# A change to a kernel

A Trainium2 kernel in raw Bass. Each change is traced through the code before it is run; then its result is given, and at the end why.

## The inputs

From the reference program:

~~~python
D_MODEL = 1024
BATCH = 1
SEQ = 256
DEPTH = 2
CTX_LEN = 256
GRID_W = 64
POOL_WIDTH = 512
POOL_WINDOWS = (2, 4, 8, 16)
POOL_GROUPS = len(POOL_WINDOWS)
POOL_GC = POOL_WIDTH // POOL_GROUPS
N_HEADS = 4
HEAD_DIM = 64
V_DIM = 2 * HEAD_DIM
QK_WIDTH = N_HEADS * 2 * HEAD_DIM
ATTN_WIDTH = N_HEADS * V_DIM
MIX_WIDTH = POOL_WIDTH + ATTN_WIDTH
IN_WIDTH = POOL_WIDTH + 2 * QK_WIDTH + ATTN_WIDTH
ROT_AXIS = HEAD_DIM // 2
ROPE_BASE = 10000.0
D_FF = 4 * D_MODEL
Q_BLOCK = 128
N_ADA = 6
EPS = 1e-6
N_EVEN = (DEPTH + 1) // 2
N_ODD = DEPTH // 2
A_HEADS = 8
A_HEAD_DIM = 64
A_WIDTH = A_HEADS * A_HEAD_DIM
MOBA_BLOCK = 256
MOBA_TOPK = 3
Q_CHUNK = 64
ROPE_THETA = 10000.0
B_HEADS = 8
B_HEAD_K = 32
B_HEAD_V = 64
B_KEY_WIDTH = B_HEADS * B_HEAD_K
B_VAL_WIDTH = B_HEADS * B_HEAD_V
GLA_GATE_RANK = 16
GLA_GATE_NORM = 16.0
GLA_CHUNK = 64
MIX_WIDTH_2 = A_WIDTH + B_VAL_WIDTH
EVEN_PROJ = 3 * A_WIDTH + 2 * B_KEY_WIDTH + B_VAL_WIDTH + GLA_GATE_RANK + B_VAL_WIDTH
def setup_inputs(seed=0):
    out = dict(first_inputs(seed))
    for name, value in second_inputs(seed + 1).items():
        if name != "x":
            out[name + "_2"] = value
    return out
def setup_inputs(seed=0):
    import zlib
    import numpy as np
    out = dict(_drawn_inputs(seed))
    spreads = {}
    factors = {'g_mix': 3.302,
     'lam_q2': 2.757,
     'lam_k2': 3.224,
     'g_subln': 4.524,
     'ffn_norm_g_2': 5.909,
     'final_norm_g_2': 22.885,
     'ev_gla_norm_g_2': 3.064,
     'od_b_a_2': 200.0,
     'od_b_x_2': 200.0,
     'od_w_in_2': 26.432,
     'od_conv_w_2': 27.096,
     'od_conv_b_2': 64.0,
     'od_w_a_2': 64.0,
     'od_w_x_2': 64.0,
     'od_lambda_2': 64.0,
     'od_w_out_2': 26.504,
     'ffn_conv_b_2': 3.389}
    for name, (base, spread) in spreads.items():
        noise = np.random.default_rng([zlib.crc32(name.encode()), seed]).standard_normal(out[name].shape)
        drawn = base * np.exp(spread * noise) if base else spread * noise
        out[name] = __import__('jax').numpy.asarray(drawn.astype(out[name].dtype))
    for name, factor in factors.items():
        out[name] = (out[name] * factor).astype(out[name].dtype)
    return out
~~~

## The kernel

This version passes the check below. Parts that the changes do not touch are left out, as marked.

~~~python
import concourse.bass as bass
from concourse import mybir
from contextlib import ExitStack
import math
import numpy as np
F32 = mybir.dt.float32
F32R = mybir.dt.float32r
I32 = mybir.dt.int32
ALU = mybir.AluOpType
ACT = mybir.ActivationFunctionType
AX_X = mybir.AxisListType.X
P = 128
D = 1024
KT = D // P
SEQ = 256
# ... lines 16 to 24 left out
N_OD, N_RG, N_ODOUT = 140, 145, 150
N_GATE = [144, 147, 148, 149]
# ... lines 27 to 34 left out
VEC = {}
V_COLS = 0
# ... lines 37 to 44 left out
    VEC[_name] = V_COLS
# ... lines 46 to 48 left out
class Steps:
    def __init__(self, eng, sem):
        self.eng, self.sem, self.n, self.loop = eng, sem, 0, None
    def step(self, ins):
        ins.then_inc(self.sem, 1)
        self.n += 1
        return ins
    def join(self):
        self.eng.wait_ge(self.sem, self.n if self.loop is None else self.loop[0] * self.loop[1] + self.n)
# ... lines 58 to 64 left out
def build_program(nc, w_stream, w_ada, x_in, vec_in, cst_in, pool_mats, gla_masks, gla_sums, w_pool, w_gk, w_gk2,
                  out):
    ctx = ExitStack()
    with ctx:
# ... lines 69 to 94 left out
        vec = place("vec", [P, V_COLS])
# ... lines 96 to 100 left out
        small = place("small", [P, 112])
        assert top[0] <= nc.sbuf_usable_end, top[0]
        KB = 1024
# ... lines 104 to 133 left out
        xr = place("xr", [P, KT, SEQ], at=r_base + 8 * KB)
        rg_r = place("rg_r", [P, KT, SEQ], at=r_base + 16 * KB)
        rg_i = place("rg_i", [P, KT, SEQ], at=r_base + 24 * KB)
# ... lines 137 to 162 left out
        rg_t = place("rg_t", [P, KT, SEQ], at=g_base + 24 * KB)
        ps = ctx.enter_context(nc.psum_tensor("ps", [P, 8, 512], F32))
# ... lines 165 to 167 left out
        hi_ready, lo_ready, gemm_done, psum_free = sem("hi_ready"), sem("lo_ready"), sem("gemm_done"), sem("psum_free")
        half_hi, half_lo, half_used = sem("half_hi"), sem("half_lo"), sem("half_used")
# ... lines 170 to 211 left out
        lam_e, lam_c, sig_r, sig_i, rg_exp, rg_s, rg_sqrt, rg_y, rg_yhi, rg_ylo, rg_log = (
            sem("lam_e"), sem("lam_c"), sem("sig_r"), sem("sig_i"), sem("rg_exp"), sem("rg_s"), sem("rg_sqrt"),
            sem("rg_y"), sem("rg_yhi"), sem("rg_ylo"), sem("rg_log"))
        out_ready, stored = sem("out_ready"), sem("stored")
        eps_set = sem("eps_set")
        act_step, dve_step = sem("act_step"), sem("dve_step")
        def V(name, i=0, n=1):
            return vec[:, VEC[name] + i:VEC[name] + i + n]
# ... lines 220 to 224 left out
        def bcl(ap, n):
            return ap.rearrange("p (m o) -> p m o", o=1).broadcast_to([ap.shape[0], ap.shape[1], n])
        S_EPS, S_STD, S_RS, S_MAX, S_Z, S_R, S_NLAM, S_GS = 0, 1, 5, 9, 25, 33, 41, 43
        S_SQRT, S_LE, S_LAMP, S_OSS, S_OSTD, S_ORS = 45, 49, 53, 64, 80, 96
        def sm(c, n=1):
            return small[:, c:c + n]
        S2 = place("small2", [P, 64])
# ... lines 232 to 259 left out
        def _(sp):
# ... lines 261 to 263 left out
            sp.dma_start(vec[:, :], vec_in).then_inc(vec_in_s, 16)
# ... lines 265 to 272 left out
            for n in range(4, 8):
                sp.wait_ge(lo_ready, n - 3)
                sp.dma_start(w_raw[:, n % 4, :], w_stream[n]).then_inc(raw_in[n % 4], 16)
            with sp.Fori(2, N_CHUNKS // 4) as it:
                for r in range(4):
                    sp.wait_ge(lo_ready, it * 4 + (r - 3))
                    sp.dma_start(w_raw[:, r, :], w_stream[bass.ds(it * 4 + r, 1)].rearrange("a p n -> p (a n)"))\
                        .then_inc(raw_in[r], 16)
            for n in range(N_CHUNKS // 4 * 4, N_CHUNKS):
                sp.wait_ge(lo_ready, n - 3)
# ... lines 283 to 288 left out
        def _(pool):
            pool.memset(sm(S_EPS), EPS).then_inc(eps_set, 1)
# ... lines 291 to 314 left out
            pool.wait_ge(psum_free, N_WIN[1])
# ... lines 316 to 319 left out
            for j in (1, 2):
# ... lines 321 to 323 left out
                nc.gpsimd.tensor_tensor(acc2[:, :, :], acc2[:, :, :], sq[:, j % 2, :, :], ALU.add).then_inc(sq_used, 1)
            pool.wait_ge(sq_used, 14)
            nc.gpsimd.tensor_tensor(acc2[:, 0, :], acc2[:, 0, :], acc2[:, 1, :], ALU.add).then_inc(sq_used, 1)
            pool.wait_ge(psum_free, N_EV)
# ... lines 328 to 341 left out
            for j in range(4):
                t = slice(2 * j, 2 * j + 2)
                pool.wait_ge(x_final, j + 1)
                PT(x[:, t, 0:SEQ], x[:, t, 0:SEQ], bcl(V("g_final", 2 * j, 2), SEQ), ALU.mult).then_inc(x_final, 1)
# ... lines 346 to 356 left out
            for c in range(4):
                pool.wait_ge(xc_hi, c + 1)
                t = slice(2 * c, 2 * c + 2)
                PT(xr_lo[:, t, :], xr[:, t, :], xr_hi[:, t, :].bitcast(F32), ALU.subtract).then_inc(g_ready, 2)
            ffn_products(1)
        @block.tensor
        def _(pe):
# ... lines 364 to 366 left out
            def start_chunk(n, at, free=None):
                pe.wait_ge(half_lo, at(n + 1))
                if isinstance(free, tuple):
                    pe.wait_ge(*free)
                elif n >= 2 and free != 0:
                    pe.wait_ge(psum_free, at(n - 1 if free is None else free))
            def gemm_f(n, hi, lo, cols, ready, at=same, bank=None, free=None, middle=None, late=None):
                start_chunk(n, at, free)
                s = n % 2
                bank = 2 * s if bank is None else bank
                for k in range(KT):
                    if k == KT // 2:
                        pe.wait_ge(lo_ready, at(n + 1))
# ... lines 380 to 393 left out
                last.then_inc(gemm_done, 1)
            def gemm_f_pair(n, hi, lo, cols, ready, at=same, free=(None, None), early=KT - 2,
                            middle=None, after=None):
                def part(n, ks, c=None):
                    s = n % 2
                    for k in ks:
                        if k == KT // 2:
                            pe.wait_ge(lo_ready, at(n + 1))
# ... lines 402 to 419 left out
                for c in range(2):
                    part(n + c, range(early, KT)).then_inc(gemm_done, 1)
            def gemm_1(n, middle, bank, free):
                start_chunk(n, same, free)
                pe.wait_ge(lo_ready, n + 1)
# ... lines 425 to 436 left out
                last.then_inc(gemm_done, 1)
# ... lines 438 to 441 left out
            def gemm_t(n, tiles, ready=None, bank=None, free=None, middle=None):
# ... lines 443 to 446 left out
                bank = 2 * s if bank is None else bank
                for i in range(tiles):
                    o = ps[:, bank + i // 2, (i % 2) * CH:(i % 2 + 1) * CH]
                    t = slice(i * P, (i + 1) * P)
                    for k in range(KT):
                        if i == 0 and k == KT // 2:
                            pe.wait_ge(lo_ready, n + 1)
# ... lines 454 to 460 left out
                last.then_inc(gemm_done, 1)
# ... lines 462 to 605 left out
            mm(ps[:, 0, 0:4], ones, small[:, S_LAMP:S_LAMP + 4], start=True, stop=True).then_inc(lam_sum, 1)
# ... lines 607 to 612 left out
            for k in range(KT):
                pe.wait_ge(h_ready, k + 1)
                for n in range(2):
                    if k == 0:
                        pe.wait_ge(half_lo, n + 1)
                    if k == KT // 2:
                        pe.wait_ge(lo_ready, n + 1)
# ... lines 620 to 627 left out
                    if k == KT - 1:
                        last.then_inc(gemm_done, 1)
                if k in (0, 1, 3):
                    first_group((1, 2, None, 3)[k])
            for l in range(2):
                n0 = N_WIN[l]
                hr = (h_ready, H0[f"win{l}"])
                for c in range(8):
                    n = n0 + c
                    bank, free = (2 * (n % 3), n - 2) if l == 0 else (None, None)
# ... lines 638 to 650 left out
                pe.wait_ge(psum_free, n0 + 8)
# ... lines 652 to 794 left out
            for c in range(12):
# ... lines 796 to 807 left out
                elif c in EV_TOKENS:
                    gemm_t(n, 2, bank=ev_bank(c), free=free, middle=lambda: ev_slot(2 * c))
# ... lines 810 to 812 left out
            def ev_out(c, ks):
                n = N_EVOUT + c
                s = n % 2
                for k in ks:
                    if k == 0:
                        pe.wait_ge(half_lo, n + 1)
                    if k == KT // 2:
                        pe.wait_ge(lo_ready, n + 1)
# ... lines 821 to 828 left out
                    if k == KT - 1:
                        last.then_inc(gemm_done, 1)
# ... lines 831 to 836 left out
            moba("V", 3)
# ... lines 838 to 853 left out
                        n = N_FFN[l] + 12 * third + c
                        if c == 0 and third == 0:
                            gemm_f(n, h_hi, h_lo, slice(0, SEQ), (h_ready, H0[f"ffn{l}"]), **norm_inside(5 + 2 * l))
                        elif c < 8:
                            gemm_f(n, h_hi, h_lo, slice(0, SEQ), None)
                        elif c == 8:
                            gemm_f_pair(n, g_hi, g_lo, slice(0, SEQ), (g_ready, G0[f"ffn{l}"] + 8 * third))
                        elif c > 9:
                            gemm_f(n, g_hi, g_lo, slice(0, SEQ), None)
            ffn(0)
            for n in range(N_OD, N_RG):
                if n == N_OD:
                    gemm_f(n, h_hi, h_lo, slice(0, SEQ), (h_ready, H0["od"]), **norm_inside(6))
                else:
# ... lines 868 to 878 stand in the diff
                        o = ps[:, 4 * (1 - w) + b, m * SEQ:(m + 1) * SEQ]
                        for kk in range(2):
                            k = 2 * b + kk
                            wh, wl = w_hi[:, s, k, m * P:(m + 1) * P], w_lo[:, s, k, m * P:(m + 1) * P]
                            mm(o, wh, xr_hi[:, k, :], start=(kk == 0), stop=False)
                            mm(o, wh, xr_lo[:, k, :], start=False, stop=False)
                            last = mm(o, wl, xr_hi[:, k, :], start=False, stop=(kk == 1))
# ... lines 886 to 892 stand in the diff
            gemm_f_pair(N_ODOUT, xr_hi, xr_lo, slice(0, SEQ), (rg_ylo, 0), early=KT // 2)
            for c in (2, 3):
                gemm_f(N_ODOUT + c, xr_hi, xr_lo, slice(0, SEQ), None)
            ffn(1)
            norm(8)
        @block.scalar
        def _(act):
            A = nc.scalar.activation
            own = Steps(act, act_step)
            def same(n):
                return n
            def split_hi(n, at=same, it=None, per=0, parts=(0, 1)):
                if n >= N_CHUNKS:
                    return
                w = 16 * (n // 4 + 1)
                for part in parts:
                    if part == 0:
                        act.wait_ge(raw_in[n % 4], w if it is None else it * (per * 4) + w)
                    if n >= 2:
                        act.wait_ge((half_used, gemm_done)[part], at(n - 1))
                    k = slice(part * KT // 2, (part + 1) * KT // 2)
                    A(w_hi[:, n % 2, k, :].rearrange("p k n -> p (k n)"), w_raw[:, n % 4, k.start * CH:k.stop * CH], ACT.Copy)\
                        .then_inc((half_hi, hi_ready)[part], 1)
            def squares(k, j, n=None):
                w = NORMS[k][3]
                if n is not None:
                    act.wait_ge(psum_free, n + 1)
                if j == 3:
                    act.wait_ge(sq_used, 3 * k + 1)
                dst = acc2[:, :, 0:w] if j == 0 else sq[:, j % 2, :, 0:w]
                if NORMS[k][0] == "raw2":
                    for i in range(2):
                        A(dst[:, i, 0:SEQ], x[:, 2 * j + i, 0:SEQ], ACT.Square, scale=V("g_final", 2 * j + i))
                    A(dst[:, :, SEQ:ALLT], x[:, 2 * j:2 * j + 2, 0:SEQ], ACT.Square).then_inc(sq_done, 1)
                    return
                A(dst, x[:, 2 * j:2 * j + 2, 0:w], ACT.Square).then_inc(sq_done, 1)
            def raw_hi(k, j):
                if k == 4 and j == 0:
                    act.wait_ge(gg_ready, 1)
                for t in (2 * j, 2 * j + 1):
                    A(h_hi[:, t, 0:SEQ], x[:, t, 0:SEQ], ACT.Copy, scale=raw_gain(k, t)).then_inc(norm_hi, 1)
# ... lines 934 to 937 left out
            def norm_root(k):
                w = NORMS[k][3]
                A(sm(S_SQRT), sm(S_EPS), ACT.Sqrt)
                if NORMS[k][0] == "raw2":
                    act.wait_ge(mean2, 1)
                    A(small[:, S_STD:S_STD + 4], S2[:, S2_M:S2_M + 4], ACT.Sqrt).then_inc(std_ready, 1)
                    return
                act.wait_ge(ss_done, k + 1)
                A(small[:, S_STD:S_STD + w // P], ps[:, 4, 0:w // P], ACT.Sqrt, bias=sm(S_EPS), scale=1.0 / D)\
# ... lines 947 to 975 left out
            def attention(units, u0, q0, l):
                def exponentials(i):
# ... lines 978 to 981 left out
                    for a in range(2):
                        last = A(prob[:, u % 2, a, 0:w], ps[:, 2 + 2 * (u % 3) + a, 0:w], ACT.Exp,
                                 bias=sm(S_MAX + 2 * (u % 4) + a), scale=0.125, accum_out=sm(S_Z + 2 * (u % 2) + a))
# ... lines 985 to 997 left out
                def out_hi(q):
                    act.wait_ge(oT_done, q + 1)
                    qt = units[4 * (q - q0)][0]
                    A(h_hi[:, 4:8, qt * P:(qt + 1) * P], ps[:, 4 + q - q0, :].rearrange("p (h t) -> p h t", h=4), ACT.Copy,
                      scale=small[:, S_GS + l:S_GS + l + 1]).then_inc(ohi_ready, 1)
# ... lines 1003 to 1027 left out
            A(c_win[:, :, C_ZERO:C_ZERO + 2], V("c", 0, 16).rearrange("p (k s) -> p k s", s=2), ACT.Silu).then_inc(c_ready, 1)
# ... lines 1029 to 1033 left out
            A(sm(S_LE, 4), ps[:, 0, 0:4], ACT.Exp).then_inc(lam_exp, 1)
            A(S2[:, 0:8], V("lam_od", 0, 8), ACT.Abs).then_inc(lam_e, 1)
            act.wait_ge(lam_e, 1)
            A(S2[:, 0:8], S2[:, 0:8], ACT.Exp, scale=-1.0).then_inc(lam_e, 1)
# ... lines 1038 to 1052 left out
            for l in range(2):
# ... lines 1054 to 1068 left out
                def quarter(it, q):
                    def at(n):
                        return n + per * q if it is None else it * per + n
                    for c in range(8):
# ... lines 1073 to 1081 left out
                        if c < 4:
                            up = 16 * l + 4 * q + c + 1 if it is None else it * 4 + (16 * l + c + 1)
                            act.wait_ge(gemm_done, at(n + 1))
# ... lines 1085 to 1123 left out
            def decays(lv):
# ... lines 1125 to 1127 left out
                A(dec[:, lv % 2, :, :].rearrange("p g t -> p (g t)"), ps[:, 6, :], ACT.Exp, scale=1.0 / 16).then_inc(l_dec, 1)
# ... lines 1129 to 1157 left out
            def gla_hi(half):
                act.wait_ge(b_oT, half + 1)
                for i in range(2):
                    last = A(h_hi[:, 2 + 2 * half + i, SEQ:ALLT], ps[:, 4 + half, i * SEQ:(i + 1) * SEQ], ACT.Copy,
                             scale=V("g_gla", 2 * half + i))
# ... lines 1163 to 1165 left out
            for c in range(12):
                n = N_EV + c
                if c == 1:
# ... lines 1169 to 1172 left out
                    A(gl_e[:, :], gl_e[:, :], ACT.Exp, scale=-1.0).then_inc(e_ready, 1)
                    act.wait_ge(e_ready, 2)
                    A(gl_e[:, :], gl_e[:, :], ACT.Ln, bias=1.0).then_inc(l_ready, 1)
# ... lines 1176 to 1183 left out
                if c in EV_ROPE:
                    act.wait_ge(gemm_done, n + 1)
# ... lines 1186 to 1191 left out
                elif c in EV_TOKENS:
                    act.wait_ge(gemm_done, n + 1)
                    dst, c0 = {4: (bv, 0), 5: (bv, 1), 6: (av, 0), 9: (av, 1), 10: (bgate, 0), 11: (bgate, 1)}[c]
# ... lines 1195 to 1204 left out
            for c in range(4):
                split_hi(N_EVOUT + c + 2, parts=(0,))
                if c < 3:
                    split_hi(N_EVOUT + c + 2, parts=(1,))
                squares(5, c, N_EVOUT + c)
                raw_hi(5, c)
            def ffn(l):
                k = 5 + 2 * l
                split_hi(N_FFN[l] + 1, parts=(1,))
                norm_root(k)
                for third in range(3):
# ... lines 1216 to 1222 left out
                    for c in range(12):
                        n = N_FFN[l] + 12 * third + c
                        ends = third == 2 and c >= 8
                        split_hi(n + 2, parts=(0,))
# ... lines 1227 to 1232 left out
                        if not (ends and c == 11):
                            split_hi(n + 2, parts=(1,))
                        if c in (2, 4, 6):
                            product_hi(c // 2 - 1)
                        if c < 8:
                            act.wait_ge(psum_free, n + 1)
                            for m in range(2):
                                o = 64 * third + 32 * (c % 2) + 2 * (c // 2) + m
                                last = A(conv_y[:, c % 2, m, :], ffn_s[:, m, :], ACT.Identity, scale=V(f"ffn{l}", o + 16),
                                         bias=V(f"ffn{l}", o + 24))
# ... lines 1243 to 1247 left out
            ffn(0)
            split_hi(N_OD + 1, parts=(1,))
            norm_root(6)
            for c in range(4):
                n = N_OD + c
                split_hi(n + 2, parts=(0,))
                if c == 0:
                    rstd_copy(6)
                split_hi(n + 2, parts=(1,))
                act.wait_ge(psum_free, n + 1)
                for m in range(2):
                    t = 2 * c + m
                    last = A(xr[:, t, :], od_s[:, m, :], ACT.Identity, scale=V("od_w", 24 + t), bias=V("od_b", t))
# ... lines 1261 to 1288 stand in the diff
                A(g, g, ACT.Gelu_apprx_tanh).then_inc(gate_act, 1)
            gelu(0, N_GATE[1])
            split_hi(N_GATE[2] + 2)
            gelu(1, N_GATE[2])
            split_hi(N_GATE[3] + 2, parts=(0,))
            gelu(2, N_GATE[3])
            split_hi(N_GATE[3] + 2, parts=(1,))
            for c in range(4):
                split_hi(N_ODOUT + c + 2, parts=(0,))
                if c < 3:
                    split_hi(N_ODOUT + c + 2, parts=(1,))
                squares(7, c, N_ODOUT + c)
                raw_hi(7, c)
            ffn(1)
            norm_root(8)
        @block.vector
        def _(dve):
            TT, TS, STT, CP = nc.vector.tensor_tensor, nc.vector.tensor_scalar, nc.vector.scalar_tensor_tensor, nc.vector.tensor_copy
# ... lines 1307 to 1309 left out
            def split_lo(n, at=same, parts=(0, 1)):
                if n >= N_CHUNKS:
                    return
                for part in parts:
                    dve.wait_ge((half_hi, hi_ready)[part], at(n + 1))
                    k = slice(part * KT // 2, (part + 1) * KT // 2)
                    TT(w_lo[:, n % 2, k, :].rearrange("p k n -> p (k n)"), w_raw[:, n % 4, k.start * CH:k.stop * CH],
                       w_hi[:, n % 2, k, :].rearrange("p k n -> p (k n)").bitcast(F32), ALU.subtract)\
                        .then_inc((half_lo, lo_ready)[part], 1)
            def add_squares(k, j):
# ... lines 1320 to 1325 left out
                TT(acc2[:, :, 0:w], acc2[:, :, 0:w], sq[:, j % 2, :, 0:w], ALU.add).then_inc(sq_used, 1)
                if j == 2:
                    dve.wait_ge(sq_used, 3 * k + 2)
                    TT(acc2[:, 0, 0:w], acc2[:, 0, 0:w], acc2[:, 1, 0:w], ALU.add).then_inc(sq_used, 1)
            def norm_diagonal(k):
                nt = NORMS[k][3] // P
                dve.wait_ge(std_ready, k + 1)
                own.step(nc.vector.reciprocal(small[:, S_RS:S_RS + nt], small[:, S_STD:S_STD + nt]))
                own.join()
                TT(diag[:, 0:nt, :], bc(ident, nt), bcl(small[:, S_RS:S_RS + nt], P), ALU.mult).then_inc(diag_ready, 1)
            def raw_lo(k, j):
                for t in (2 * j, 2 * j + 1):
                    dve.wait_ge(norm_hi, KT * H_NORM[k] + t + 1)
                    STT(h_lo[:, t, 0:SEQ], x[:, t, 0:SEQ], raw_gain(k, t), h_hi[:, t, 0:SEQ].bitcast(F32), ALU.mult, ALU.subtract)\
# ... lines 1340 to 1345 left out
            def norm_apply(k, rows_at=None, rows_done=None):
                mode, p1, p2, w = NORMS[k]
                dve.wait_ge(rbc_ready, k + 1)
                if mode == "out":
                    for t in range(KT):
                        STT(y_out[:, t, 0:w], x[:, t, 0:w], V(p1, t), ps[:, 5, 0:w], ALU.mult, ALU.mult).then_inc(out_ready, 1)
# ... lines 1352 to 1373 left out
            def ada_rows(done):
                dve.wait_ge(ada_done, done)
                CP(rows[:, :], ps[:, 7, 0:CH]).then_inc(rows_ready, 1)
            def ada_columns(l, group, n, tile0, it=None, part=None):
                dve.wait_ge(col_done, group - 1 if it is None else it + (group - 1))
                dst = ada[:, l, tile0:tile0 + 2 * n, :] if it is None else ada[:, l, bass.ds(it * 2 * n + tile0, 2 * n), :]
                b0 = VEC[f"b_ada{l}"] + tile0
                bias = vec[:, b0:b0 + 2 * n] if it is None else vec[:, bass.ds(it * 2 * n + b0, 2 * n)]
# ... lines 1382 to 1406 left out
            def rope_add(dst, c, tmp, n):
                dve.wait_ge(psum_free, n + 1)
# ... lines 1409 to 1418 left out
            def attention(units, u0, q0, l):
                def maxima(i):
# ... lines 1421 to 1425 left out
                    TS(small[:, c:c + 2], small[:, c:c + 2], -0.125, None, ALU.mult).then_inc(nmax, 1)
# ... lines 1427 to 1445 left out
                def normed(q):
# ... lines 1447 to 1449 left out
                    TT(o_n[:, q % 2, :].rearrange("p (h d) -> p h d", h=4), o_raw[:, q - q0, :].rearrange("p (h d) -> p h d", h=4),
                       bcl(small[:, c:c + 4], P), ALU.mult).then_inc(on_ready, 1)
# ... lines 1452 to 1485 left out
            def gated(n, tile0, l, part, at=same):
                dve.wait_ge(gemm_done, at(n + 1))
# ... lines 1488 to 1493 left out
                last.then_inc(psum_free, 1)
            def added(n, tile0, at=same, freed=1):
                dve.wait_ge(gemm_done, at(n + 1))
                t = slice(tile0, tile0 + 2)
                TT(x[:, t, 0:SEQ], ps[:, 2 * (n % 2):2 * (n % 2) + 2, 0:SEQ], x[:, t, 0:SEQ], ALU.add).then_inc(psum_free, freed)
# ... lines 1499 to 1502 left out
            TT(S2[:, S2_GG:S2_GG + KT], V("g_final", 0, KT), V("mix_g0", 0, KT), ALU.mult).then_inc(gg_ready, 1)
            dve.wait_ge(sq_done, 2)
            TT(acc2[:, :, :], acc2[:, :, :], sq[:, 1, :, :], ALU.add).then_inc(sq_used, 1)
# ... lines 1506 to 1516 left out
            TT(acc2[:, 0, :], acc2[:, 0, :], acc2[:, 1, :], ALU.add).then_inc(sq_used, 1)
            dve.wait_ge(cst_in_s, 16)
            norm_diagonal(0)
            def first_columns(group):
# ... lines 1521 to 1523 left out
                for half in range(2):
                    t = 2 * group + half
                    own.step(TT(ada[:, 0, t:t + 9:8, :], ps[:, 6, 4 * half:4 * half + 4].rearrange("p (i s) -> p i s", s=2),
                                bcl(vec[:, VEC["b_ada0"] + t:VEC["b_ada0"] + t + 9:8], 2), ALU.add))
                own.join()
                t = 2 * group
                STT(mod[:, 0, 0, t:t + 2, :], ada[:, 0, 8 + t:10 + t, :], 1.0, bcl(V("g_mix0", t, 2), 2), ALU.add, ALU.mult)\
                    .then_inc(first_mod, 1)
            def first_raw(t):
# ... lines 1533 to 1535 left out
                for s in range(2):
                    c = slice(s * SEQ, (s + 1) * SEQ)
                    last = STT(h_raw[:, t % 2, c], x[:, t, c], mod[:, 0, 0, t, s:s + 1], ps[:, 5, c], ALU.mult, ALU.mult)
                last.then_inc(norm_raw, 1)
            def first_lo(t):
                dve.wait_ge(norm_hi, t + 1)
                for s in range(2):
                    c = slice(s * SEQ, (s + 1) * SEQ)
                    last = STT(h_lo[:, t, c], h_raw[:, t % 2, c], ada[:, 0, t, s:s + 1], h_hi[:, t, c].bitcast(F32), ALU.add,
# ... lines 1545 to 1549 left out
            split_lo(0, parts=(0,))
            first_lo(0)
            split_lo(1, parts=(0,))
            first_raw(1)
            first_lo(1)
            for group in range(1, 4):
                first_columns(group)
                first_raw(2 * group)
                if group == 1:
                    split_lo(0, parts=(1,))
# ... lines 1560 to 1562 left out
                if group == 1:
                    split_lo(1, parts=(1,))
            def lambdas():
                dve.wait_ge(lam_exp, 1)
                for l in range(2):
                    own.step(TT(sm(S_NLAM + l), sm(S_LE + 2 * l + 1), sm(S_LE + 2 * l), ALU.subtract))
                    own.step(TS(sm(S_GS + l), V(f"g_sub{l}"), 1.0 - LAM_INIT[l], None, ALU.mult))
                    own.join()
                    own.step(TS(sm(S_NLAM + l), sm(S_NLAM + l), -LAM_INIT[l], None, ALU.add))
                dve.wait_ge(lam_e, 2)
                e_, s_, q_, p_ = S2[:, 0:8], S2[:, 24:32], S2[:, 32:40], S2[:, 40:48]
                def then(ins):
                    own.step(ins)
                    own.join()
                then(TS(s_, e_, 2.0, None, ALU.add))
                then(nc.vector.reciprocal(s_, s_))
                then(TT(s_, s_, e_, ALU.mult))
                then(TT(q_, s_, s_, ALU.mult))
                then(TS(p_, q_, 1.0 / 17, 1.0 / 15, ALU.mult, ALU.add))
                for k in (13, 11, 9, 7, 5, 3, 1):
                    then(TT(p_, p_, q_, ALU.mult))
                    then(TS(p_, p_, 1.0 / k, None, ALU.add))
# ... lines 1585 to 1591 stand in the diff
                    n = N_WIN[l] + c
                    b = 2 * (n % 3) if l == 0 else 2 * (n % 2)
                    split_lo(n + 2, parts=(0,))
                    dve.wait_ge(gemm_done, n + 1)
                    if c < 4:
                        dst = (qT, kT)[c // 2]
                        rope(dst, c % 2, b, cos, sin, rope_tmp, ALLT if l == 0 or c >= 2 else SEQ).then_inc(psum_free, 1)
                        rope_add(dst, c % 2, rope_tmp, n)
                    else:
                        dst = (v_tok, u_tok)[c // 2 - 2]
                        nt = 4 if l == 0 or c < 6 else 2
                        CP(dst[:, 0:nt, (c % 2) * CH:(c % 2 + 1) * CH],
                           ps[:, b:b + nt // 2, :].rearrange("p b (t n) -> p (b t) n", t=2)).then_inc(psum_free, 1)
                    split_lo(n + 2, parts=(1,))
# ... lines 1606 to 1617 left out
                for c in range(4):
                    n = N_WOUT[l] + c
                    split_lo(n + 2, parts=(0,))
                    gated(n, 2 * c, l, 16)
                    if c < 3:
                        split_lo(n + 2, parts=(1,))
                    if c:
                        add_squares(2 * l + 1, c)
                def mlp_gain():
                    own.step(ada_mod(l, 1))
                    split_lo(N_MLP[l] + 1, parts=(1,))
                    own.join()
# ... lines 1630 to 1638 left out
                def quarter(it, q):
                    def at(n):
                        return n + per * q if it is None else it * per + n
                    for c in range(8):
# ... lines 1643 to 1645 left out
                        if not ends:
                            split_lo(m, at if it is not None else same, (0,))
                        if c < 4:
# ... lines 1649 to 1653 left out
                            TT(relu2[:, :, 0:w], relu[:, c % 2, :, 0:w], relu[:, c % 2, :, 0:w], ALU.mult)\
                                .then_inc(psum_free, 1)
                            dve.wait_ge(psum_free, at(n + 1))
# ... lines 1657 to 1696 left out
            TS(S2[:, S2_M:S2_M + 2], S2[:, S2_M:S2_M + 2], 1.0 / D, EPS, ALU.mult, ALU.add).then_inc(mean2, 1)
# ... lines 1698 to 1701 left out
            def moba(step, u):
# ... lines 1703 to 1717 left out
                elif step == "V":
# ... lines 1719 to 1722 left out
                    TT(a_o[:, u % 2, :].rearrange("p (h d) -> p h d", h=4), ps[:, B + 2, 0:SEQ].rearrange("p (h d) -> p h d", h=4),
                       bcl(small[:, S_R + m4:S_R + m4 + 4], 64), ALU.mult).then_inc(m_o, 1)
# ... lines 1725 to 1742 left out
            def ev_slot(slot):
# ... lines 1744 to 1753 left out
                if slot == PV_SLOT:
                    for t in range(2):
                        dve.wait_ge(b_sqr, t + 1)
                        nc.vector.tensor_reduce(small[:, S_OSS + 8 * t:S_OSS + 8 * t + 8],
                                                b_sq[:, :].rearrange("p (h d) -> p h d", h=8), AX_X, ALU.add).then_inc(b_ssr, 1)
                for step in moba_steps(slot):
                    moba(*step)
                if slot == PV_SLOT + 1:
# ... lines 1762 to 1764 left out
                    for t in range(2):
                        TT(b_o[:, t, :].rearrange("p (h d) -> p h d", h=8), ps[:, 5 + t, :].rearrange("p (h d) -> p h d", h=8),
                           bcl(small[:, S_ORS + 8 * t:S_ORS + 8 * t + 8], 64), ALU.mult).then_inc(b_on, 1)
# ... lines 1768 to 1781 left out
            for c in range(12):
# ... lines 1783 to 1787 left out
                if c == 0:
# ... lines 1789 to 1791 left out
                    dve.wait_ge(gemm_done, n + 1)
                    STT(bq[:, :, :], ps[:, 0:2, 0:SEQ], 32 ** -0.5, bc(rbc, 2), ALU.mult, ALU.mult).then_inc(ev_free[0], 1)
# ... lines 1794 to 1796 left out
                if c == 1:
                    dve.wait_ge(gemm_done, n + 1)
# ... lines 1799 to 1805 left out
                if c in EV_ROPE:
                    dst = (ak, aq)[c % 2] if c < 4 else (ak, aq)[c - 7]
# ... lines 1808 to 1834 left out
            def ffn(l):
# ... lines 1836 to 1838 left out
                for third in range(3):
                    pair0, g0 = 12 * l + 4 * third, G0[f"ffn{l}"] + 8 * third
                    for c in range(12):
# ... lines 1842 to 1844 left out
                        if c < 8:
# ... lines 1846 to 1849 left out
                            dve.wait_ge(gemm_done, n + 1)
                            TT(ffn_s[:, :, :], ps[:, 2 * (n % 2):2 * (n % 2) + 2, 0:SEQ], bc(rbc, 2), ALU.mult)\
                                .then_inc(psum_free, 1)
                            split_lo(n + 2, parts=(1,))
                            dve.wait_ge(conv0, 24 * l + 8 * third + c + 1)
                            for back in (1, 2):
                                for t in range(2):
                                    o = 64 * third + 32 * (c % 2) + 8 * (2 - back) + 2 * (c // 2) + t
                                    y = conv_y[:, c % 2, t, back:SEQ]
                                    last = STT(y, ffn_s[:, t, 0:SEQ - back], V(f"ffn{l}", o), y, ALU.mult, ALU.add)
                                    if back == 1:
                                        own.step(last)
                                if back == 1:
                                    own.join()
# ... lines 1864 to 1873 left out
                        if not (ends and c == 11):
                            split_lo(n + 2, parts=(1,))
# ... lines 1876 to 1881 left out
            split_lo(N_OD + 1, parts=(1,))
            norm_diagonal(6)
            for c in range(4):
                n = N_OD + c
                b = 2 * (n % 2)
                split_lo(n + 2, parts=(0,))
# ... lines 1888 to 1891 left out
                dve.wait_ge(gemm_done, n + 1)
                TT(od_s[:, :, :], ps[:, b:b + 2, 0:SEQ], bc(rbc, 2), ALU.mult).then_inc(psum_free, 1)
                split_lo(n + 2, parts=(1,))
                dve.wait_ge(xc0, c + 1)
                for back in (1, 2, 3):
                    for m in range(2):
                        t = 2 * c + m
                        y = xr[:, t, back:SEQ]
                        last = STT(y, od_s[:, m, 0:SEQ - back], V("od_w", 8 * (3 - back) + t), y, ALU.mult, ALU.add)
                        if back < 3:
                            own.step(last)
                    if back < 3:
                        own.join()
                last.then_inc(xc_done, 1)
            def copy_gate(j):
                n = N_GATE[j]
# ... lines 1908 to 1914 stand in the diff
                dve.wait_ge(rg_exp, half + 1)
                own.step(TT(rg_r[:, t, :], rg_a[:, t, :], rg_a[:, t, :], ALU.mult))
                own.join()
                STT(rg_t[:, t, :], rg_r[:, t, :], 1.0, rg_t[:, t, :], ALU.add, ALU.mult).then_inc(rg_s, 1)
# ... lines 1919 to 1925 stand in the diff
                    own.step(nc.vector.tensor_tensor_scan(rg_t[:, k, :], rg_a[:, k, :], rg_i[:, k, :], 0.0, ALU.mult, ALU.add))
            def gated_y(i):
                own.join()
                dve.wait_ge(gate_act, i + 1)
                t = RG_TILES[i]
                TT(rg_r[:, t, :], rg_t[:, t, :], gate[:, t, :], ALU.mult).then_inc(rg_y, 1)
            def y_split(i):
                t = RG_TILES[i]
                dve.wait_ge(rg_y, i + 1)
# ... lines 1935 to 1969 stand in the diff
            y_split(1)
            y_split(2)
            split_lo(N_GATE[3] + 2, parts=(1,))
            for c in range(4):
                split_lo(N_ODOUT + c + 2, parts=(0,))
                added(N_ODOUT + c, 2 * c)
                if c < 3:
                    split_lo(N_ODOUT + c + 2, parts=(1,))
                raw_lo(7, c)
                if c:
                    add_squares(7, c)
            ffn(1)
            norm(8)
# ... lines 1983 to 1989 left out
def constants():
# ... lines 1991 to 2009 left out
    for g, w in enumerate((2, 4, 8, 16)):
# ... lines 2011 to 2028 left out
def layout(i):
    a = {k: np.asarray(v) for k, v in i.items()}
    two = {k[:-2]: v for k, v in a.items() if k.endswith("_2")}
    parts = []
# ... lines 2033 to 2079 left out
    vec = np.concatenate(cols, 1)
# ... lines 2081 to 2106 left out
~~~

## The check

Each version is built for the chip and then run in the instruction-level simulator with its race detector on. The run must end, and the outputs must be finite and agree with the reference within bounds. A version can fail by a data race, a semaphore race, a deadlock, NaN or inf, wrong values, a read of memory that it has not written, or a refusal by the build. The simulator fills memory that was never written with NaN and refuses most reads of bytes that still belong to an earlier tile. The race detector takes semaphore waits and drains, with what follows from them, as order. Queue order serves between TensorE's matmuls and transposes, except in the row-tile case below; on another engine it does not order a compute instruction's write after an earlier compute instruction's read, whatever the distance. It also counts as data races, when nothing orders them, two engines on one PSUM bank and 32-partition quadrant, reads included; two matmuls from different row tiles of one tiling mode into one bank and quadrant; and two Pool instructions in which different Q7 cores both read or both write the same 16 partitions, the cores being counted from each operand's start partition. A wait on an engine's compute instruction covers its earlier compute instructions. Most reads of SBUF or PSUM bytes last written under another tensor's name are refused, padding included.

## Change 1, to the kernel above

~~~diff
--- before.py
+++ after.py
@@ -868,11 +868,13 @@
                     gemm_f(n, h_hi, h_lo, slice(0, SEQ), None)
             for w in range(2):
                 n = N_RG + w
-                pe.wait_ge(lo_ready, n + 1)
+                pe.wait_ge(half_lo, n + 1)
                 if w:
                     pe.wait_ge(psum_free, N_RG)
                 s = n % 2
                 for b in range(4):
+                    if b == 2:
+                        pe.wait_ge(lo_ready, n + 1)
                     if w == 0:
                         pe.wait_ge(g_ready, G0["od"] + 2 * b + 2)
                     for m in range(2):
@@ -886,7 +888,7 @@
                     if b == 1:
                         last.then_inc(half_used, 1)
                 last.then_inc(gemm_done, 1)
-            for n, bank, done in zip(N_GATE[1:], (6, 4, 2), ((sig_r, 1), (sig_r, 2), (sig_i, 1))):
+            for n, bank, done in zip(N_GATE[1:], (4, 6, 2), ((sig_r, 1), (sig_r, 2), (sig_i, 2))):
                 pe.wait_ge(*done)
                 gemm_f(n, h_hi, h_lo, slice(0, SEQ), None, bank=bank, free=N_RG)
             pe.wait_ge(sig_i, 2)
@@ -1261,28 +1263,36 @@
                 last.then_inc(xc0, 1)
                 act.wait_ge(xc_done, c + 1)
                 A(xr_hi[:, 2 * c:2 * c + 2, :], xr[:, 2 * c:2 * c + 2, :], ACT.Copy).then_inc(xc_hi, 1)
-            A(sm(S_SQRT), sm(S_EPS), ACT.Sigmoid)
+            A(sm(S_SQRT), sm(S_EPS), ACT.Tanh)
             split_hi(N_GATE[0] + 2)
-            for w, (dst, name, done) in enumerate(((rg_r, "b_a", sig_r), (rg_i, "b_x", sig_i))):
-                split_hi(N_RG + w + 2, parts=(0,))
-                act.wait_ge(gemm_done, N_RG + w + 1)
-                for half in (1, 0):
-                    for t in range(4 * half, 4 * half + 4):
-                        last = A(dst[:, t, :], ps[:, 4 * (1 - w) + t // 2, (t % 2) * SEQ:(t % 2 + 1) * SEQ], ACT.Sigmoid,
-                                 bias=V(name, t))
-                    last.then_inc(done, 1)
-                split_hi(N_RG + w + 2, parts=(1,))
-            for half in range(2):
+            def half_sigmoid(dst, name, w, half, done):
+                for t in range(4 * half, 4 * half + 4):
+                    last = A(dst[:, t, :], ps[:, 4 * (1 - w) + t // 2, (t % 2) * SEQ:(t % 2 + 1) * SEQ], ACT.Tanh,
+                             bias=V(name, t), scale=0.5)
+                last.then_inc(done, 1)
+            def decay(half):
                 t = slice(4 * half, 4 * half + 4)
                 act.wait_ge(rg_log, half + 1)
                 A(rg_a[:, t, :], rg_r[:, t, :], ACT.Exp, scale=-1.0)
                 A(rg_t[:, t, :], rg_r[:, t, :], ACT.Tanh).then_inc(rg_exp, 1)
-                if half == 0:
-                    split_hi(N_GATE[1] + 2)
+            split_hi(N_RG + 2, parts=(0,))
+            act.wait_ge(lam_c, 1)
+            act.wait_ge(gemm_done, N_RG + 1)
+            half_sigmoid(rg_r, "b_a", 0, 0, sig_r)
+            half_sigmoid(rg_r, "b_a", 0, 1, sig_r)
+            split_hi(N_RG + 2, parts=(1,))
+            decay(0)
+            split_hi(N_RG + 3, parts=(0,))
+            decay(1)
+            act.wait_ge(gemm_done, N_RG + 2)
+            half_sigmoid(rg_i, "b_x", 1, 0, sig_i)
+            half_sigmoid(rg_i, "b_x", 1, 1, sig_i)
+            split_hi(N_RG + 3, parts=(1,))
             for half in range(2):
                 act.wait_ge(rg_s, half + 1)
                 a = rg_t[:, 4 * half:4 * half + 4, :]
                 A(a, a, ACT.Sqrt).then_inc(rg_sqrt, 1)
+            split_hi(N_GATE[1] + 2)
             def gelu(i, chunk):
                 act.wait_ge(psum_free, chunk + 1)
                 g = gate[:, RG_TILES[i], :]
@@ -1585,7 +1595,8 @@
                 then(STT(p_, p_, 2.0, s_, ALU.mult, ALU.mult))
                 then(TS(q_, V("lam_od", 0, 8), -1.0, 0.0, ALU.mult, ALU.max))
                 then(TT(p_, p_, q_, ALU.add))
-                TS(S2[:, 8:16], p_, 8.0, None, ALU.mult).then_inc(lam_c, 1)
+                then(TS(vec[:, VEC["b_a"]:VEC["b_a"] + 16], vec[:, VEC["b_a"]:VEC["b_a"] + 16], 0.5, None, ALU.mult))
+                TS(S2[:, 8:16], p_, 4.0, None, ALU.mult).then_inc(lam_c, 1)
             for l in range(2):
                 cos, sin = C("cos"), C("sin")
                 for c in range(8):
@@ -1908,7 +1919,7 @@
                 if j != 2:
                     split_lo(n + 2, parts=(0,))
                 dve.wait_ge(gemm_done, n + 1)
-                b = (2 * (n % 2), 6, 4, 2)[j]
+                b = (2 * (n % 2), 4, 6, 2)[j]
                 TT(gate[:, 2 * j:2 * j + 2, :], ps[:, b:b + 2, 0:SEQ], bc(rbc, 2), ALU.mult).then_inc(psum_free, 1)
             def decay(half):
                 t = slice(4 * half, 4 * half + 4)
@@ -1919,7 +1930,7 @@
             def recurrence_input(half):
                 t = slice(4 * half, 4 * half + 4)
                 dve.wait_ge(rg_sqrt, half + 1)
-                own.step(TT(rg_i[:, t, :], rg_i[:, t, :], rg_t[:, t, :], ALU.mult))
+                own.step(STT(rg_i[:, t, :], rg_i[:, t, :], 0.5, rg_t[:, t, :], ALU.mult, ALU.mult))
             def recurrence(half):
                 own.join()
                 for k in range(4 * half, 4 * half + 4):
@@ -1935,35 +1946,40 @@
                 CP(xr_hi[:, t, :], rg_r[:, t, :]).then_inc(rg_yhi, 1)
                 dve.wait_ge(rg_yhi, i + 1)
                 TT(xr_lo[:, t, :], rg_r[:, t, :], xr_hi[:, t, :].bitcast(F32), ALU.subtract).then_inc(rg_ylo, t.stop - t.start)
+            def log_decay(half):
+                t = slice(4 * half, 4 * half + 4)
+                dve.wait_ge(sig_r, half + 1)
+                STT(rg_r[:, t, :], rg_r[:, t, :], 1.0, bcl(S2[:, 8 + 4 * half:12 + 4 * half], SEQ), ALU.add, ALU.mult)\
+                    .then_inc(rg_log, 1)
+            def gated_input(half):
+                t = slice(4 * half, 4 * half + 4)
+                dve.wait_ge(sig_i, half + 1)
+                return STT(rg_i[:, t, :], rg_i[:, t, :], 1.0, xr[:, t, :], ALU.add, ALU.mult)
             copy_gate(0)
             split_lo(N_GATE[0] + 2, parts=(1,))
-            split_lo(N_RG + 2)
+            split_lo(N_RG + 2, parts=(0,))
+            dve.wait_ge(lam_c, 1)
+            log_decay(0)
+            log_decay(1)
+            split_lo(N_RG + 2, parts=(1,))
+            decay(0)
             split_lo(N_RG + 3, parts=(0,))
-            dve.wait_ge(lam_c, 1)
-            for half in range(2):
-                t = slice(4 * half, 4 * half + 4)
-                dve.wait_ge(sig_r, 2 - half)
-                TT(rg_r[:, t, :], rg_r[:, t, :], bcl(S2[:, 8 + 4 * half:12 + 4 * half], SEQ), ALU.mult).then_inc(rg_log, 1)
-            dve.wait_ge(sig_i, 1)
-            TT(rg_i[:, 4:6, :], rg_i[:, 4:6, :], xr[:, 4:6, :], ALU.mult).then_inc(psum_free, 2)
-            dve.wait_ge(psum_free, N_RG + 2)
-            own.step(TT(rg_i[:, 6:8, :], rg_i[:, 6:8, :], xr[:, 6:8, :], ALU.mult))
-            dve.wait_ge(sig_i, 2)
-            own.step(TT(rg_i[:, 0:4, :], rg_i[:, 0:4, :], xr[:, 0:4, :], ALU.mult))
+            decay(1)
+            own.step(gated_input(0))
+            gated_input(1).then_inc(psum_free, 2)
             split_lo(N_RG + 3, parts=(1,))
-            decay(0)
-            copy_gate(1)
-            split_lo(N_GATE[1] + 2, parts=(1,))
-            decay(1)
+            own.join()
             recurrence_input(0)
             recurrence(0)
+            copy_gate(1)
+            dve.wait_ge(psum_free, N_RG + 2)
+            recurrence_input(1)
+            split_lo(N_GATE[1] + 2, parts=(1,))
+            gated_y(0)
+            y_split(0)
+            recurrence(1)
             copy_gate(2)
-            gated_y(0)
-            recurrence_input(1)
-            y_split(0)
-            split_lo(N_GATE[2] + 2, parts=(0,))
-            recurrence(1)
-            split_lo(N_GATE[2] + 2, parts=(1,))
+            split_lo(N_GATE[2] + 2)
             copy_gate(3)
             gated_y(1)
             gated_y(2)
~~~

### Trace

**Step 1. The hunks.**
- PE, chunks 145 and 146 (`N_RG + w`): the entry wait becomes `half_lo`; `lo_ready` moves to `b == 2`.
- PE, gates 147, 148, 149: banks (6, 4, 2) become (4, 6, 2); the third wait becomes `sig_i` 2.
- ACT: Sigmoid becomes Tanh with scale 0.5; half order (1, 0) becomes (0, 1); `decay` runs before the second gate's PSUM reads; `split_hi` calls move; a `lam_c` wait is added.
- DVE `lambdas`: 16 columns of `vec` from `b_a` are halved in place; factor 8 becomes 4.
- DVE `copy_gate`: banks as on PE.
- DVE `recurrence_input`: STT with 0.5.
- DVE tail: `log_decay` and `gated_input` as STT with +1; the order of decays, gate copies and splits changes.

**Step 2. Weight halves on PE.** Does any matmul read `w_lo` before it is written? With `k = 2 * b + kk`, b = 0, 1 read k = 0..3, the part 0 that `half_lo` counts. For b = 2, 3 the reads are k = 4..7, behind `pe.wait_ge(lo_ready, n + 1)`. Chunk 145 waits for 146 and chunk 146 for 147. In `split_lo`, part 0 increments `half_lo` and part 1 `lo_ready`, one each per chunk. The halves match.

**Step 3. PSUM banks.** Chunk 145 (w = 0) writes banks 4..7, chunk 146 writes 0..3. `half_sigmoid(..., 0, 0, sig_r)` reads `4 + t // 2` for t = 0..3, banks 4 and 5, so `sig_r` 1 means 4, 5 are read and `sig_r` 2 means 6, 7. Gate 147 writes 4, 5 after `sig_r` 1, gate 148 writes 6, 7 after `sig_r` 2. Gate 149 writes 2, 3; those are read by w = 1, half 1, counted by `sig_i` 2, which is its new wait. With the new half order `sig_i` 1 would have been too early, and the line uses 2.

`copy_gate` takes `b = (0, 4, 6, 2)[j]`, since 144 is even. While PE fills 4, 5, ACT reads 6, 7 or 0..3: always different banks. While PE fills 6, 7, DVE reads 4, 5 after `gemm_done` 148. Chunk 150 uses 0, 1 after `sig_i` 2, and chunk 151 uses 2, 3 after `psum_free` 150, which only `copy_gate(3)` brings. No collision of the kind the Trainium skill's PSUM page describes (two engines on one bank and quadrant) is left.

**Step 4. `psum_free` values.** After `copy_gate(0)` the count is 145; `gated_input(1).then_inc(psum_free, 2)` gives 147; gates 1, 2, 3 give 148, 149, 150. Can `copy_gate(1)` increment first? Between them stand `own.join()`, `recurrence_input(0)` as an own step, and the join in `recurrence(0)`. That last wait covers `gated_input(1)`. So 147 precedes 148, and `gelu(0, N_GATE[1])`, which waits for 148, is met by the copy of chunk 147.

**Step 5. Deadlock, walked through the three queues.**
- ACT `split_hi(146)` needs `half_used` 145 and `gemm_done` 145: chunk 144. DVE `copy_gate(0)` splits 146 part 0, copies, then part 1.
- ACT splits 147 part 0 on `half_used` 146, the b == 1 increment of chunk 145. Then `gemm_done` 146, both tanh halves, 147 part 1.
- DVE splits 147 part 0, runs `log_decay(0)` and `(1)` on `sig_r` 1, 2, then 147 part 1, then `decay(0)` on `rg_exp` 1.
- ACT `decay(0)` needs `rg_log` 1, given before. Then 148 part 0 on `half_used` 147: chunk 146 needs `psum_free` 145 and `lo_ready` 147, both given. Then `decay(1)`.
- ACT reads w = 1 on `gemm_done` 147, gives `sig_i` 1, 2, splits 148 part 1, takes `rg_s` 1, 2, gives `rg_sqrt`, then splits 149 after chunk 147, whose `lo_ready` 148 came from DVE.
- DVE `recurrence_input(0)` needs `rg_sqrt` 1; `copy_gate(1)` needs `half_hi` 150 and `gemm_done` 148. ACT reaches both without a later DVE result.
- DVE `gated_y(0)` needs `gate_act` 1, from gelu at `psum_free` 148. Then `copy_gate(2)` gives 149; ACT has split 150 on chunk 148, whose weights need `lo_ready` 149, issued before `gated_y(0)`.
- `split_lo(150)`, then `copy_gate(3)` wants `half_hi` 152; ACT gives it after gelu 1 at 149, once chunk 149 has passed half.

The splits stay in chunk order on both engines: 147, 147, 148, 148, 149, 149, 150, 151. No cycle.

**Step 6. Same-engine hazards on DVE.** The Trainium skill's VectorE page says that a same-engine read after write needs a semaphore. `gated_input(0)` is an own step and `own.join()` stands before `recurrence_input(0)`. `gated_input(1)` is covered by the wait for 147 before `recurrence_input(1)`. `recurrence(1)` joins after that step, so the scan neither reads `rg_i` too soon nor overwrites `rg_t` while it is read. `gated_y(0)` joins after the scans of half 0 and writes `rg_r[0:4]`, last read by `decay(0)`'s STT; the join covers that earlier read. `y_split(0)` overwrites `xr_hi`, `xr_lo` after `sig_i`, hence after `gemm_done` 147.

**Step 7. ACT against DVE in `rg_r`, `rg_t`, `rg_a`.** ACT writes `rg_r`, `sig_r` orders the in-place STT, `rg_log` orders Exp and Tanh, and `rg_exp` on the later Tanh orders DVE's square into `rg_r`. `rg_s` and `rg_sqrt` order the root. These waits close each edge.
`decay` now runs while PE still works on chunk 146. Do `rg_a` or `rg_t` share bytes with `xr_hi`, `xr_lo`? `rg_t` sits at `g_base + 24 * KB`; the placements of `rg_a`, `xr_hi`, `xr_lo` are left out. `rg_a` is read by the scan of half 1 after `y_split(0)` has begun to write those operands, which makes sharing less likely but does not settle it.

**Step 8. The bias columns.** `V(name, t)` is read by ACT under Tanh; the halving is a `then` (step and join) before the TS that increments `lam_c`, and `act.wait_ge(lam_c, 1)` stands before the first `half_sigmoid`. `log_decay` waits for `lam_c` too. The count 16 covers `b_x` only if it follows `b_a` directly in `VEC`; the table is left out. Two 8-column names used side by side fit this.

**Step 9. Arithmetic and legality.** ACTIVATE is func(scale * in + bias), so Tanh(0.5 z + 0.5 b) is 2 sigmoid − 1. (tanh + 1) * 4 sp equals 8 sp sigmoid. (tanh + 1) * xr is doubled, and the 0.5 in `recurrence_input` undoes it. (1 + a²) tanh(−log a) still gives 1 − a². STT operands are SBUF fp32 of shape [128, 4, 256], the decay factor broadcast by `bcl`; each STT keeps two tensors and an immediate.
One suspicion stays: 1 + tanh cancels for strongly negative arguments, with an absolute error of the order of 1e-7 in the gate. After the root that is at worst around 1e-4 times the root of 8 sp, in elements that are near zero themselves. Against bounds that are not printed this is a small risk.

**Step 10. Weighing.** No certain fault stands. The riskiest new access is gate 149's write to banks 2, 3 under the reversed half order, closed by `(sig_i, 2)`. What remains open is the unseen placement of `rg_a`, the unseen adjacency of `b_a` and `b_x`, and the cancellation. The forecast is a pass, with wrong values or a data race as the lesser possibilities.

Verdict before the run: it passes the check (chance of passing: 82 in 100).

### Result

The version passed the check.

## Why change 1 passed

A near version failed with a data race:

~~~text
RaceCondition: Single-core race (core 0)
READ(rg_i_106) without proper synchronization with prior op WRITE(rg_i_106) which is DVE instruction #1220, but this READ is only synchronized with DVE instructions through #1218.
Prior Instruction I-13576 : DVE TensorScalarPtr wait:S[sig_i]>=1 out=[dt.float32@rg_i_106_set:[[2048, 128], [1, 1024]]] in=[dt.float32@rg_i_106_set:[[2048, 128], [1, 1024]], 1, dt.float32@xr_104_set:[[2048, 128], [1, 1024]]] op0=AluOpType.add reverse0=False op1=AluOpType.mult reverse1=False apply_transpose=False is_tensor_scalar_addr=False is_scalar_tensor_tensor=True is_tensor_tensor_scan=False negate_second_output=False  update:S[dve_step]++1
[cut]
~~~

From that version to this one:

~~~diff
--- before.py
+++ after.py
@@ -1955,5 +1955,5 @@
                 t = slice(4 * half, 4 * half + 4)
                 dve.wait_ge(sig_i, half + 1)
-                own.step(STT(rg_i[:, t, :], rg_i[:, t, :], 1.0, xr[:, t, :], ALU.add, ALU.mult))
+                return STT(rg_i[:, t, :], rg_i[:, t, :], 1.0, xr[:, t, :], ALU.add, ALU.mult)
             copy_gate(0)
             split_lo(N_GATE[0] + 2, parts=(1,))
@@ -1966,13 +1966,12 @@
             split_lo(N_RG + 3, parts=(0,))
             decay(1)
-            dve.wait_ge(sig_i, 2)
+            own.step(gated_input(0))
+            gated_input(1).then_inc(psum_free, 2)
+            split_lo(N_RG + 3, parts=(1,))
             own.join()
-            for half in range(2):
-                gated_input(half)
-            nc.vector.memset(small[:, S_SQRT:S_SQRT + 1], 0.0).then_inc(psum_free, 2)
-            split_lo(N_RG + 3, parts=(1,))
             recurrence_input(0)
             recurrence(0)
             copy_gate(1)
+            dve.wait_ge(psum_free, N_RG + 2)
             recurrence_input(1)
             split_lo(N_GATE[1] + 2, parts=(1,))
~~~

The easiest break is a same-engine read after write on `rg_i`. `gated_input(half)` writes it on DVE and `recurrence_input(half)` reads it there soon after.

In this version `own.step(gated_input(0))` counts the half 0 write on `dve_step`. The `own.join()` that follows both `gated_input` calls waits for that count before `recurrence_input(0)`. For half 1, `gated_input(1).then_inc(psum_free, 2)` raises the count from 145 to 147, and `dve.wait_ge(psum_free, N_RG + 2)` stands before `recurrence_input(1)`; the join inside `recurrence(0)` already covers that write.

The near version had its `own.join()` before the `gated_input` loop, so the steps made inside were not waited for before `recurrence_input(0)`. Its message names the write: I-13576, an add-and-multiply STT on `rg_i` waiting for `sig_i` >= 1, so half 0, and updating `dve_step`. The read is ordered only through #1218 while the write is #1220. The reader is not printed; it is likely the STT of `recurrence_input(0)`.

The deciding rule comes from the message and the Trainium skill's VectorE page: queue order on DVE does not make a read after a write safe; a wait does.

The trace in hindsight. The forecast was right. Step 6 decided it: it placed `own.join()` between `gated_input(0)` and `recurrence_input(0)`, and the 147 wait before `recurrence_input(1)`. The near run shows the first of the two to matter; it says nothing of the second, whose write the join inside `recurrence(0)` covers as well. The last step instead called gate 149's bank the riskiest access; that is a ranking, and `(sig_i, 2)` does close it.



Step 7 left the placement of `rg_a` open, step 8 the adjacency of `b_a` and `b_x`, and step 9 the cancellation against unprinted bounds. Step 6's `rg_r[0:4]` rests on `RG_TILES`, which is not printed. The pass settles these for the simulator and this input only; on a chip they are not run.

To carry over. When a DVE tail is reordered, check that a wait that covers each in-place write, or an explicit drain, stands after it and before the DVE instruction that reads it; a join that stands before the write does not order that read after it.
